# Transformer trunk: gated feed-forwards, convolutions and attention with cumulative gate bias

A Trainium2 kernel in raw Bass, and a series of changes to it. Each change is traced through the code, then its result is given.

The kernel runs a list of phases, each cut into groups of four weight units, with one instruction stream per engine and explicit semaphores between them. Each weight unit is split into a high part by the scalar engine (`split_hi`) and a low part by the vector engine (`split_lo`), and the tensor engine sums three partial products per operand pair into PSUM banks. `pair` phases form gated projections, `resid` phases but the last add a projection into `x` and prepare the next norm, and Pool sums the squares in `sq` for that norm. The attention phase builds scores in `bank[t % 3]` and adds cumulative gate terms through selector matmuls. Buffers such as `hid`, `sq` and the banks are reused, and counts on `x_new`, `sq_added`, `ylo_ready` and others say when each reuse may begin.

## The inputs

The reference program's inputs, by name, type and shape:

~~~text
x: float32 [1, 512, 1024]
ffn1_norm: float32 [2, 1024]
ffn1_w_gate: float32 [2, 1024, 2816]
ffn1_w_up: float32 [2, 1024, 2816]
ffn1_w_down: float32 [2, 2816, 1024]
mix_norm: float32 [2, 1024]
ffn2_norm: float32 [2, 1024]
ffn2_w_gate: float32 [2, 1024, 2816]
ffn2_w_up: float32 [2, 1024, 2816]
ffn2_w_down: float32 [2, 2816, 1024]
ev_w_in: float32 [1, 1024, 2568]
ev_b_f: float32 [1, 8]
ev_conv_w: float32 [1, 31, 512]
ev_conv_b: float32 [1, 512]
ev_conv_norm: float32 [1, 512]
ev_q_norm: float32 [1, 64]
ev_k_norm: float32 [1, 64]
ev_w_out: float32 [1, 1024, 1024]
od_w_in: float32 [1, 1024, 3072]
od_conv_w: float32 [1, 3, 1024]
od_w_out: float32 [1, 1024, 1024]
~~~

## The kernel

This version passes the check below. Parts that the changes do not touch are left out, as marked.

~~~python
import math
from contextlib import ExitStack
import concourse.bass as bass
from concourse import mybir
P = 128
BANKS = 8
EPS = 1e-6
MASKED = -1.0e30
class Phase:
    def __init__(self, kind, units, row_tiles, **more):
        self.kind, self.units, self.row_tiles = kind, units, row_tiles
        self.groups = units // 4
        self.norm = more.get("norm")
        self.next_norm = more.get("next_norm")
        self.gate = more.get("gate")
        self.source = more.get("source")
        self.weights = more.get("weights")
        self.factor = more.get("factor", 1.0)
        self.next = None
def plan(phases):
    unit = pair = gate_act = h = 0
    for n, ph in enumerate(phases):
# ... lines 23 to 33 left out
def trunk(nc, t_in, out):
    f32, f32r = mybir.dt.float32, mybir.dt.float32r
    ACT, ALU, AX = mybir.ActivationFunctionType, mybir.AluOpType, mybir.AxisListType
    x_in = t_in["x"]
    _, S, D = x_in.shape
    FF = t_in["ffn1_w_gate"].shape[2]
    CONV = t_in["ev_conv_w"].shape[2]
    TAPS = t_in["ev_conv_w"].shape[1]
    TAPS_C = t_in["od_conv_w"].shape[1]
    HEADS = t_in["ev_b_f"].shape[1]
    HD = t_in["ev_q_norm"].shape[1]
    ATT = HEADS * HD
    KD, KF, TB = D // P, FF // P, S // P
    CB, AB = CONV // P, ATT // P
    HALF = KF // 2
    QK = 2 * AB
# ... lines 50 to 71 left out
    A_GATE, QKP, VP, A_OUT = phases[2], phases[3], phases[4], phases[5]
    LAST = phases[-1]
    TOTAL = LAST.unit0 + LAST.units
# ... lines 75 to 80 left out
    def at(name, shape, dt, offset):
        return nc.alloc_sbuf_tensor_at(name, shape, dt, offset=offset)
    def own(name, shape, dt=f32):
        return at(name, shape, dt, room(4 * math.prod(shape[1:])))
    ROW = 4 * S
    SLOT = P * HALF
    x = own("x", [P, KD, S])
    XG = room(2 * KD * ROW)
    xg_hi, xg_lo = at("xg_hi", [P, KD, S], f32r, XG), at("xg_lo", [P, KD, S], f32r, XG + KD * ROW)
    H = room(2 * KF * ROW)
# ... lines 91 to 94 left out
    GATE, ACTED, SCALED, HID = room(2 * ROW), room(2 * ROW), room(ROW), room(ROW)
# ... lines 96 to 104 left out
    GAINS = 6 * KD
    V_CB, V_CN, V_OD = GAINS, GAINS + CB, GAINS + 2 * CB
    V_Q = V_OD + TAPS_C * KD
    NVEC = V_Q + 2
# ... lines 109 to 124 left out
    VAT = H + 4 * AB * ROW
    v_hi, v_lo = at("v_hi", [P, TB, ATT], f32r, VAT), at("v_lo", [P, TB, ATT], f32r, VAT + TB * ATT * 4)
    wf_hi, wf_lo = at("wf_hi", [P, KD, P], f32r, VAT), at("wf_lo", [P, KD, P], f32r, VAT + KD * P * 4)
    CAT = VAT + 2 * TB * ATT * 4
# ... lines 129 to 131 left out
    AIN = CAT + 2 * KD * ROW
# ... lines 133 to 135 left out
    a_rough, a_corr = at("a_rough", [P, S], f32, AIN + 2 * ROW), at("a_corr", [P, S], f32, AIN + 3 * ROW)
    a_nrm = at("a_nrm", [P, 2, S], f32, AIN)
    a_act = at("a_act", [P, 2, S], f32, AIN + 2 * ROW)
    head_fan = at("head_fan", [2 * HEADS, QK, P], f32, SCALED)
    qk_nrm = at("qk_nrm", [P, 2, S], f32, ACTED)
    lf = [at(f"lf{i}", [HEADS, S], f32, a) for i, a in enumerate((GATE, GATE + ROW, ACTED, ACTED + ROW, HID))]
    CP = P
    row_sel = at("row_sel", [CP, HEADS, P], f32r, GATE)
    cum_r, ncum_r = at("cum_r", [CP, S], f32r, SCALED), at("ncum_r", [CP, S], f32r, HID)
    probs = at("probs", [P, 2, S], f32, ACTED)
    pt_hi = [at(f"pt_hi{i}", [P, TB, S], f32r, XG + 2 * i * TB * ROW) for i in range(2)]
    pt_lo = [at(f"pt_lo{i}", [P, TB, S], f32r, XG + (2 * i + 1) * TB * ROW) for i in range(2)]
    y_hi, y_lo = at("y_hi", [P, KD, S], f32r, H), at("y_lo", [P, KD, S], f32r, H + KD * ROW)
# ... lines 149 to 153 left out
    STEPS = HEADS * TB + 5
    TAPS_A, TAPS_QK = [0, 9, 9, 9], [5] * QK
    left = TAPS * CB - sum(TAPS_A) - sum(TAPS_QK)
    TAPS_T = [2] * (left // 2) + [left % 2]
# ... lines 158 to 161 left out
    SRC = {"h": (h_hi, h_lo), "cat": (cat_hi, cat_lo), "y": (y_hi, y_lo)}
    def raws(ap):
        return ap.bitcast(f32)
    with ExitStack() as ctx:
        bank = [ctx.enter_context(nc.psum_tensor(f"bank{i}", [P, S], f32)) for i in range(BANKS)]
        def sem(name):
            return ctx.enter_context(nc.semaphore(name))
# ... lines 169 to 249 left out
        def _(pool):
            pool.memset(ident[:, :], 0.0).then_inc(consts_ready, 1)
            pool.memset(ones[:, :], 1.0).then_inc(consts_ready, 1)
            pool.memset(sq_sum[:, :], 0.0).then_inc(sq_cleared, 1)
            pool.wait_ge(consts_ready, 2)
            pool.affine_select(out=ident[:, :], in_=ident[:, :], compare_op=ALU.not_equal, fill=1.0, base=0,
                               pattern=[[-1, P]], channel_multiplier=1).then_inc(consts_ready, 1)
            pool.memset(head_sel[:, :, :], 0.0).then_inc(sel_ready, 1)
            pool.wait_ge(sel_ready, 1)
            for t in range(QK):
                for half in range(2):
                    pool.memset(head_sel[half * HD:(half + 1) * HD, t, 2 * t + half:2 * t + half + 1], 1.0)\
                        .then_inc(sel_ready, 1)
            pool.wait_ge(sel_ready, 1 + 2 * QK)
            pool.memset(raws(mask_r[:, :]), 0.0).then_inc(mask_cleared, 1)
            pool.wait_ge(mask_cleared, 1)
            pool.affine_select(out=mask_r[:, :], in_=raws(mask_r[:, :]), compare_op=ALU.is_ge, fill=MASKED, base=0,
                               pattern=[[-1, P]], channel_multiplier=1).then_inc(sel_ready, 1)
            def add_squares(norm):
                if norm:
                    pool.wait_ge(ssq_done, norm)
                    pool.memset(sq_sum[:, :], 0.0).then_inc(sq_cleared, 1)
                pool.wait_ge(sq_cleared, norm + 1)
                with pool.Fori(0, KD // 2) as g:
                    for half in range(2):
                        pool.wait_ge(sq_ready, g * 2 + (KD * norm + half + 1))
                        pool.tensor_tensor(sq_sum[:, :], sq_sum[:, :], sq[:, half, :], ALU.add)\
                            .then_inc(sq_added, 1)
                        pool.wait_ge(sq_added, g * 2 + (KD * norm + half + 1))
            def gates(ph):
                pool.wait_ge(rstd_ready, ph.norm + 1)
# ... lines 281 to 295 left out
            for ph in phases:
                if ph.norm == 0 and ph.kind == "pair":
                    add_squares(0)
                if ph is A_GATE:
                    pool.wait_ge(unit_done, ph.unit0)
                    pool.memset(raws(wf_hi[:, :, :]), 0.0).then_inc(wf_cleared, 1)
                    pool.memset(raws(wf_lo[:, :, :]), 0.0).then_inc(wf_cleared, 1)
                if ph.kind == "pair":
                    gates(ph)
# ... lines 305 to 309 left out
                if ph is A_GATE:
# ... lines 311 to 315 left out
                    pool.affine_select(out=view, in_=view, compare_op=ALU.not_equal, fill=1.0, base=0,
                                       pattern=[[-2, QK], [-1, 2], [0, HD]], channel_multiplier=1)\
                        .then_inc(fan_ready, 1)
                if ph is VP:
                    pool.wait_ge(qklo_ready, QK)
                    pool.memset(raws(row_sel[:, :, :]), 0.0).then_inc(rsel_step, 1)
                    pool.memset(raws(cum_r[:, :]), 0.0).then_inc(cum_cleared, 1)
                    pool.memset(raws(ncum_r[:, :]), 0.0).then_inc(cum_cleared, 1)
                    for n, off in enumerate(range(0, CP, 32)):
                        pool.wait_ge(rsel_step, n + 1)
                        pool.affine_select(out=row_sel[:, :, :], in_=raws(row_sel[:, :, :]), compare_op=ALU.not_equal,
                                           fill=1.0, base=-off, pattern=[[-1, HEADS], [0, P]],
                                           channel_multiplier=1).then_inc(rsel_ready if off == CP - 32 else rsel_step, 1)
                    pool.wait_ge(ssq_done, 2)
                    for b in range(1, CB):
                        pool.wait_ge(a_sq, b + 1)
                        if b > 1:
                            pool.wait_ge(a_added, b - 1)
                        first = sq[:, 0, :] if b == 1 else sq_sum[:, :]
                        pool.tensor_tensor(sq_sum[:, :], first, sq[:, b % 2, :], ALU.add).then_inc(a_added, 1)
                if ph.kind == "resid" and ph.next_norm is not None:
                    if ph is A_OUT:
                        pool.wait_ge(a_sum, 1)
                    add_squares(ph.next_norm)
        @block.scalar
        def _(act):
# ... lines 342 to 364 left out
            def split_hi(ph, g, u):
                if u >= 4 and isinstance(g, int) and g == ph.groups - 1:
                    ph, g, u = ph.next, 0, u - 4
                    if ph is None:
                        return
                n = ph.row_tiles * P
                i = ph.unit0 + u if not isinstance(g, int) else ph.unit0 + u + 4 * g
                if isinstance(g, int):
                    act.wait_ge(w_arrived[u % 4], 16 * (i // 4 + 1))
                    if i >= 2:
                        act.wait_ge(unit_done, i - 1)
                else:
                    act.wait_ge(w_arrived[u % 4], g * 16 + 16 * (i // 4 + 1))
                    act.wait_ge(unit_done, g * 4 + (i - 1))
                act.activation(w_hi[:, u % 2, 0:n], raw[:, u % 4, 0:n], ACT.Copy).then_inc(whi_ready, 1)
            def new_x(j, half, norm):
                act.wait_ge(x_new, j + (KD * norm + 1))
                if norm == 0:
                    act.wait_ge(sq_added, j - half)
                elif not isinstance(j, int) or KD * norm + j >= 2:
                    act.wait_ge(sq_added, j + (KD * norm - 1))
                one = bass.ds(j, 1)
                act.activation(xg_hi[:, one, :], x[:, one, :], ACT.Copy, scale=vec[:, bass.ds(j + norm * KD, 1)])\
                    .then_inc(xhi_ready, 1)
                act.activation(sq[:, half:half + 1, :], x[:, one, :], ACT.Square).then_inc(sq_ready, 1)
            def norm_root(ready, n, mean, out_root, done):
                act.wait_ge(ready, n)
                act.activation(out_root, mean, ACT.Sqrt).then_inc(done, 1)
            def pair(ph):
                def group(g):
                    first = isinstance(g, int) and g == 0
                    for u in range(4):
                        f, par = g * 2 + u // 2, u // 2
                        if not (first and u == 1):
                            split_hi(ph, g, u + 2)
                        if first and u == 0:
                            norm_root(mean_ready, ph.norm + 1, mean_sq[:, :], root[:, :], root_ready)
                            split_hi(ph, g, 3)
                        if u % 2 == 0 and ph.gate != "none":
                            func = ACT.Silu if ph.gate == "silu" else ACT.Sigmoid
                            act.wait_ge(gate_scaled, f + (ph.pair0 + 1))
                            if not first:
                                act.wait_ge(gate_ready, f + (ph.pair0 - 1))
                            act.activation(acted[:, par, :], gate[:, par, :], func).then_inc(gate_acted, 1)
                        if u % 2 == 1 and ph.gate == "silu":
                            act.wait_ge(pair_out, f + (ph.pair0 + 1))
                            act.activation(h_hi[:, bass.ds(f, 1), :], hid[:, :], ACT.Copy).then_inc(hhi_ready, 1)
                run_groups(act, ph, group)
            def run_groups(eng, ph, group):
                group(0)
                if ph.groups > 2:
                    with eng.Fori(1, ph.groups - 1) as g:
                        group(g)
                if ph.groups > 1:
                    group(ph.groups - 1)
            def resid(ph):
                per_tile = 2 if ph.row_tiles == HALF else 1
                def group(g):
                    for u in range(4):
                        split_hi(ph, g, u + 2)
                        if u % per_tile == per_tile - 1 and ph.next_norm is not None:
                            j = g * (4 // per_tile) + u // per_tile
                            new_x(j, (u // per_tile) % 2, ph.next_norm)
                        if ph is LAST and u % 2 == 1:
                            send(g * 2 + u // 2 - 1, 1 - u // 2)
                run_groups(act, ph, group)
                if ph is LAST:
                    send(KD - 1, 1)
                    for i in range(2):
                        act.wait_ge(out_sent[i], 16 * (KD // 2))
            def send(j, par):
                if isinstance(j, int):
                    if j < 0:
                        return
                    if j >= 2:
                        act.wait_ge(out_sent[par], 16 * (j // 2))
                else:
                    act.wait_ge(out_sent[par], (j - par) * 8)
                act.wait_ge(out_turned, j + 1)
                act.activation(out_rows[:, par, :, :], bank[6 + par][:, :].rearrange("p (t c) -> p t c", t=TB),
                               ACT.Copy).then_inc(out_staged, 1)
                act.wait_ge(out_staged, j + 1)
                act.dma_start(out[0].rearrange("(t p) d -> p t d", p=P)[:, :, bass.ds(j * P, P)],
                              out_rows[:, par, :, :]).then_inc(out_sent[par], 16)
            def attention(ph):
                for t in range(STEPS):
                    h, qb = t // TB, t % TB
                    if t < HEADS * TB:
                        n = (qb + 1) * P
                        act.wait_ge(max_ready, t + 1)
                        if t >= 2:
                            act.wait_ge(probs_turned, t - 1)
                        act.activation(probs[:, t % 2, 0:n], bank[t % 3][:, 0:n], ACT.Exp,
                                       bias=neg_max[:, t:t + 1], accum_out=row_sum[:, t:t + 1]).then_inc(exp_done, 1)
                    if 0 <= t - 2 < HEADS * TB:
                        tt = t - 2
                        h, qb = tt // TB, tt % TB
                        act.wait_ge(probs_turned, tt + 1)
                        if h >= 2:
                            act.wait_ge(pv_done, h - 1)
                        act.activation(pt_hi[h % 2][:, 0:qb + 1, qb * P:(qb + 1) * P],
                                       bank[4 + tt % 2][:, 0:(qb + 1) * P].rearrange("p (k q) -> p k q", q=P),
                                       ACT.Copy).then_inc(pthi_ready, 1)
                    if t >= 8 and (t - 8) % TB == 0:
                        h = (t - 8) // TB
                        p0 = (h % 2) * HD
                        act.wait_ge(pv_done, h + 1)
                        act.activation(cat_hi[p0:p0 + HD, CB + h // 2, :], bank[6 + h % 2][p0:p0 + HD, :], ACT.Copy)\
                            .then_inc(ohi_ready, 1)
                    for b in blocks_done_at(t):
                        act.wait_ge(conv_done, b + 1)
                        if b >= 2:
                            act.wait_ge(a_added, 1)
                        act.activation(sq[:, b % 2, :], conv[:, b, :], ACT.Square).then_inc(a_sq, 1)
                norm_root(am_ready, 1, a_mean[:, :], a_root[:, :], ar_ready)
                for b in range(CB):
                    act.wait_ge(a_scaled, b + 1)
                    if b >= 2:
                        act.wait_ge(alo_ready, b - 1)
                    act.activation(a_act[:, b % 2, :], a_nrm[:, b % 2, :], ACT.Silu,
                                   scale=vec[:, V_CN + b:V_CN + b + 1]).then_inc(a_acted, 1)
                    act.wait_ge(a_acted, b + 1)
                    act.activation(cat_hi[:, b, :], a_act[:, b % 2, :], ACT.Copy).then_inc(ahi_ready, 1)
            act.wait_ge(consts_ready, 3)
            act.activation(ident_r[:, :], ident[:, :], ACT.Copy).then_inc(identr_ready, 1)
            act.wait_ge(vec_ready, 2)
            act.activation(qk_gain[:, 0:1], vec[:, V_Q:V_Q + 1], ACT.Copy, scale=1.0 / math.sqrt(HD))\
                .then_inc(qgain_ready, 1)
            act.activation(qk_gain[:, 1:2], vec[:, V_Q + 1:V_Q + 2], ACT.Copy).then_inc(qgain_ready, 1)
            with act.Fori(0, KD // 2) as g:
                for half in range(2):
                    new_x(g * 2 + half, half, 0)
            split_hi(phases[0], 0, 0)
            split_hi(phases[0], 0, 1)
            for ph in phases:
                if ph.kind == "pair":
                    pair(ph)
                elif ph.kind == "resid":
                    resid(ph)
                elif ph.kind == "single":
                    for i in range(ph.units):
                        split_hi(ph, i // 4, i % 4 + 2)
                        act.wait_ge(y_out, i + 1)
                        act.activation(y_hi[:, i, :], hid[:, :], ACT.Copy).then_inc(yhi_ready, 1)
                elif ph.kind == "qk":
                    act.wait_ge(wf_arrived, 32)
                    act.wait_ge(wf_cleared, 2)
                    act.activation(wf_hi[:, :, 0:HEADS], wf_raw[:, :, :], ACT.Copy).then_inc(wfhi_ready, 1)
                    for i in range(ph.units):
                        split_hi(ph, i // 4, i % 4 + 2)
                        if i == 1:
                            act.wait_ge(lf_in, 1)
                            act.activation(lf[1][:, :], lf[0][:, :], ACT.Abs).then_inc(lf_abs, 1)
                            act.wait_ge(lf_abs, 1)
                            act.activation(lf[2][:, :], lf[1][:, :], ACT.Exp, scale=-1.0).then_inc(lf_exp, 1)
                            act.wait_ge(lf_exp, 1)
                            act.activation(lf[3][:, :], lf[2][:, :], ACT.Ln, bias=1.0).then_inc(lf_log, 1)
# ... lines 522 to 525 left out
                elif ph.kind == "v":
# ... lines 527 to 532 left out
                    for tb in range(TB):
                        act.wait_ge(col_ready, 1)
                        act.activation(v_hi[:, tb, :], bank[tb][:, :], ACT.Copy, scale=rstd_col[:, tb:tb + 1])\
                            .then_inc(vhi_ready, 1)
                    act.wait_ge(qgain_ready, 2)
                    for t in range(QK):
                        dst = q_hi if t < AB else k_hi
                        act.wait_ge(qk_scaled, t + 1)
                        act.activation(dst[:, t % AB, :], qk_nrm[:, t % 2, :], ACT.Copy,
                                       scale=qk_gain[:, t // AB:t // AB + 1]).then_inc(qkhi_ready, 1)
                    act.wait_ge(cum_cleared, 2)
                    for r in range(0, CP, HD):
                        act.activation(cum_r[r:r + HEADS, :], cum[:, :], ACT.Copy).then_inc(cumhi_ready, 1)
                        act.activation(ncum_r[r:r + HEADS, :], cum[:, :], ACT.Copy, scale=-1.0)\
                            .then_inc(cumhi_ready, 1)
                    attention(ph)
        @block.vector
        def _(dve):
            links = [0]
            def link(instruction):
                links[0] += 1
                instruction.then_inc(step, 1)
                dve.wait_ge(step, links[0])
            def run_groups(ph, group):
                group(0)
                if ph.groups > 2:
                    with dve.Fori(1, ph.groups - 1) as g:
                        group(g)
                if ph.groups > 1:
                    group(ph.groups - 1)
            def split_lo(ph, g, u):
                if u >= 4 and isinstance(g, int) and g == ph.groups - 1:
                    ph, g, u = ph.next, 0, u - 4
                    if ph is None:
                        return
                n = ph.row_tiles * P
                dve.wait_ge(whi_ready, g * 4 + (ph.unit0 + u + 1))
                dve.tensor_tensor(w_lo[:, u % 2, 0:n], raw[:, u % 4, 0:n], raws(w_hi[:, u % 2, 0:n]), ALU.subtract)\
                    .then_inc(wlo_ready, 1)
            def xg_low(j, norm):
                dve.wait_ge(xhi_ready, j + (KD * norm + 1))
                one = bass.ds(j, 1)
                dve.scalar_tensor_tensor(xg_lo[:, one, :], x[:, one, :], vec[:, bass.ds(j + norm * KD, 1)],
                                         raws(xg_hi[:, one, :]), ALU.mult, ALU.subtract).then_inc(xlo_ready, 1)
            def invert(mean, rough_, corr_, out_, size):
                link(dve.tensor_tensor(corr_, rough_, rough_, ALU.mult))
# ... lines 579 to 600 left out
            def pair(ph):
                def group(g):
                    first = isinstance(g, int) and g == 0
                    for u in range(4):
                        f, half = g * 2 + u // 2, u // 2
                        if not (first and u == 1):
                            split_lo(ph, g, u + 2)
                        if first and u == 0:
                            dve.wait_ge(ssq_done, ph.norm + 1)
                            dve.tensor_scalar(mean_sq[:, :], bank[6][:, :], 1.0 / D, EPS, ALU.mult, ALU.add)\
                                .then_inc(mean_ready, 1)
                            dve.wait_ge(root_ready, ph.norm + 1)
                            link(dve.reciprocal(rough[:, :], root[:, :]))
                            split_lo(ph, g, 3)
                            invert(mean_sq[:, :], rough[:, :], corr[:, :], rstd[:, :], D).then_inc(rstd_ready, 1)
                            dve.wait_ge(rstd_ready, ph.norm + 1)
                        dve.wait_ge(unit_done, g * 4 + (ph.unit0 + u + 1))
                        if u % 2 == 0:
                            dve.tensor_tensor(gate[:, half, :], bank[u][:, :], rstd[:, :], ALU.mult)\
                                .then_inc(gate_scaled, 1)
                            continue
                        dve.wait_ge(gate_ready, f + (ph.pair0 + 1))
                        if ph.gate == "silu":
                            dve.tensor_tensor(hid[:, :], bank[u][:, :], scaled[:, :], ALU.mult).then_inc(pair_out, 1)
                            dve.wait_ge(hhi_ready, f + (ph.h0 + 1))
                            one = bass.ds(f, 1)
                            dve.tensor_tensor(h_lo[:, one, :], hid[:, :].unsqueeze(1), raws(h_hi[:, one, :]),
                                              ALU.subtract).then_inc(hlo_ready, 1)
                        elif ph.gate == "sigmoid":
                            dve.tensor_tensor(a_in[:, f, :], bank[u][:, :], scaled[:, :], ALU.mult)\
                                .then_inc(pair_out, 1)
                            conv_taps(TAPS_A[f])
                        else:
                            c1, o1 = c_in[:, bass.ds(f, 1), :], c_out[:, bass.ds(f, 1), :]
                            dve.tensor_tensor(c1, bank[u][:, :].unsqueeze(1), scaled[:, :].unsqueeze(1), ALU.mult)\
                                .then_inc(pair_out, 1)
                            dve.wait_ge(pair_out, f + (ph.pair0 + 1))
                            for s in range(TAPS_C):
                                wk = vec[:, bass.ds(f + (V_OD + (TAPS_C - 1 - s) * KD), 1)]
                                if s == 0:
                                    op = dve.tensor_scalar(o1, c1, wk, None, ALU.mult)
                                else:
                                    o_, c_ = c_out[:, bass.ds(f, 1), s:S], c_in[:, bass.ds(f, 1), 0:S - s]
                                    op = dve.scalar_tensor_tensor(o_, c_, wk, o_, ALU.mult, ALU.add)
                                if s < TAPS_C - 1:
                                    op.then_inc(conv3_step, 1)
                                    dve.wait_ge(conv3_step, f * (TAPS_C - 1) + (s + 1))
                                else:
                                    op.then_inc(conv3_done, 1)
                run_groups(ph, group)
            def resid(ph):
                per_tile = 2 if ph.row_tiles == HALF else 1
                def group(g):
                    for u in range(4):
                        if u % per_tile == per_tile - 1:
                            j, half = g * (4 // per_tile) + u // per_tile, (u // per_tile) % 2
                            one = bass.ds(j, 1)
                            dve.wait_ge(unit_done, g * 4 + (ph.unit0 + u + 1))
                            ps = bank[4 + half][:, :].unsqueeze(1)
                            if ph is LAST:
                                if not isinstance(j, int) or j >= 2:
                                    dve.wait_ge(out_turned, j - 1)
                                dve.scalar_tensor_tensor(fin[:, half:half + 1, :], ps, ph.factor, x[:, one, :],
                                                         ALU.mult, ALU.add).then_inc(x_new, 1)
                            else:
                                dve.scalar_tensor_tensor(x[:, one, :], ps, ph.factor, x[:, one, :],
                                                         ALU.mult, ALU.add).then_inc(x_new, 1)
                        split_lo(ph, g, u + 2)
                        if u % per_tile == per_tile - 1 and ph is not LAST:
                            xg_low(j, ph.next_norm)
                run_groups(ph, group)
            def attention(ph):
                split_lo(ph, 0, 2)
                split_lo(ph, 0, 3)
                heads = slice(0, 2 * HEADS)
                dve.wait_ge(qk_sum, QK)
                dve.wait_ge(cum_ready, 1)
                dve.tensor_scalar(mean_sq[heads, :], bank[6][heads, :], 1.0 / HD, EPS, ALU.mult, ALU.add)\
                    .then_inc(qk_mean, 1)
                dve.wait_ge(qk_root, 1)
                link(dve.reciprocal(rough[heads, :], root[heads, :]))
                invert(mean_sq[heads, :], rough[heads, :], corr[heads, :], rstd[heads, :], HD).then_inc(qk_rstd, 1)
                split_lo(ph, 0, 4)
                split_lo(ph, 0, 5)
                for tb in range(TB):
                    dve.wait_ge(vhi_ready, tb + 1)
                    dve.scalar_tensor_tensor(v_lo[:, tb, :], bank[tb][:, :], rstd_col[:, tb:tb + 1],
                                             raws(v_hi[:, tb, :]), ALU.mult, ALU.subtract).then_inc(vlo_ready, 1)
                for t in range(QK):
                    lo, hi = (q_lo, q_hi) if t < AB else (k_lo, k_hi)
                    dve.wait_ge(qk_fanned, t + 1)
                    dve.tensor_tensor(qk_nrm[:, t % 2, :], qk_raw[:, t, :], bank[4 + t % 2][:, :], ALU.mult)\
                        .then_inc(qk_scaled, 1)
                    dve.wait_ge(qkhi_ready, t + 1)
                    dve.scalar_tensor_tensor(lo[:, t % AB, :], qk_nrm[:, t % 2, :], qk_gain[:, t // AB:t // AB + 1],
                                             raws(hi[:, t % AB, :]), ALU.mult, ALU.subtract).then_inc(qklo_ready, 1)
                dve.wait_ge(cumhi_ready, 2 * (CP // HD))
                for r in range(32, CP, HD):
                    dve.tensor_tensor(cum_r[r:r + HEADS, :], cum[:, :], raws(cum_r[0:HEADS, :]), ALU.subtract)\
                        .then_inc(cumlo_ready, 1)
                    dve.tensor_tensor(ncum_r[r:r + HEADS, :], raws(cum_r[0:HEADS, :]), cum[:, :], ALU.subtract)\
                        .then_inc(cumlo_ready, 1)
                for t in range(STEPS):
                    if t < HEADS * TB:
                        n = (t % TB + 1) * P
                        dve.wait_ge(scores_done, t + 1)
                        dve.tensor_reduce(neg_max[:, t:t + 1], bank[t % 3][:, 0:n], AX.X, ALU.max, negate=True)\
                            .then_inc(max_ready, 1)
# ... lines 709 to 715 left out
                    if 0 <= t - 2 < HEADS * TB:
# ... lines 717 to 720 left out
                        dve.tensor_tensor(pt_lo[h % 2][dst],
                                          bank[4 + tt % 2][:, 0:(qb + 1) * P].rearrange("p (k q) -> p k q", q=P),
                                          raws(pt_hi[h % 2][dst]), ALU.subtract).then_inc(ptlo_ready, 1)
                    if t >= 8 and (t - 8) % TB == 0:
                        h = (t - 8) // TB
                        p0 = (h % 2) * HD
                        dve.wait_ge(ohi_ready, h + 1)
                        dve.tensor_tensor(cat_lo[p0:p0 + HD, CB + h // 2, :], bank[6 + h % 2][p0:p0 + HD, :],
                                          raws(cat_hi[p0:p0 + HD, CB + h // 2, :]), ALU.subtract).then_inc(olo_ready, 1)
                    conv_taps(TAPS_T[t] if t < len(TAPS_T) else 0)
                dve.wait_ge(a_sum, 1)
# ... lines 732 to 745 left out
            with dve.Fori(0, KD // 2) as g:
                for half in range(2):
                    dve.wait_ge(x_turned, g * 2 + (half + 1))
                    dve.tensor_copy(x[:, bass.ds(g * 2 + half, 1), :], bank[4 + half][:, :].unsqueeze(1))\
                        .then_inc(x_new, 1)
# ... lines 751 to 753 left out
            for ph in phases:
                if ph.kind == "pair":
                    pair(ph)
                elif ph.kind == "resid":
                    resid(ph)
                elif ph.kind == "single":
                    for i in range(ph.units):
                        split_lo(ph, i // 4, i % 4 + 2)
                        dve.wait_ge(unit_done, ph.unit0 + i + 1)
                        dve.wait_ge(y_gated, i + 1)
                        if i:
                            dve.wait_ge(ylo_ready, i)
                        dve.tensor_tensor(hid[:, :], bank[i % 4][:, :], c_out[:, i, :], ALU.mult).then_inc(y_out, 1)
                        dve.wait_ge(yhi_ready, i + 1)
                        dve.tensor_tensor(y_lo[:, i, :], hid[:, :], raws(y_hi[:, i, :]), ALU.subtract)\
                            .then_inc(ylo_ready, 1)
                elif ph.kind == "qk":
                    dve.wait_ge(wfhi_ready, 1)
                    dve.tensor_tensor(wf_lo[:, :, 0:HEADS], wf_raw[:, :, :], raws(wf_hi[:, :, 0:HEADS]), ALU.subtract)\
                        .then_inc(wflo_ready, 1)
                    dve.wait_ge(col_done, 1)
# ... lines 775 to 796 left out
        def _(pe):
            def product(dst, a, b, start, stop):
                pe.matmul(dst, a[0], b[0], start=start, stop=False)
                pe.matmul(dst, a[0], b[1], start=False, stop=False)
                return pe.matmul(dst, a[1], b[0], start=False, stop=stop)
            def weights(ph, u):
                return [unit_view(ph, t, u % 2) for t in (w_hi, w_lo)]
            def run_groups(ph, group):
                group(0)
                if ph.groups > 1:
                    with pe.Fori(1, ph.groups) as g:
                        group(g)
            def projection(ph, g, u, wait_x=False):
                pe.wait_ge(wlo_ready, g * 4 + (ph.unit0 + u + 1))
                wh, wl = weights(ph, u)
                for k in range(KD):
                    if wait_x:
                        pe.wait_ge(xlo_ready, KD * ph.norm + k + 1)
                    last = product(bank[u][:, :], (wh[:, k, :], wl[:, k, :]), (xg_hi[:, k, :], xg_lo[:, k, :]),
                                   k == 0, k == KD - 1)
                last.then_inc(unit_done, 1)
            def pair(ph):
                def group(g):
                    first = isinstance(g, int) and g == 0
                    for u in range(4):
                        if not first:
                            pe.wait_ge((gate_scaled, pair_out)[u % 2], g * 2 + (ph.pair0 + u // 2 - 1))
                        projection(ph, g, u, wait_x=first and u == 0)
                        if first and u == 0:
                            pe.wait_ge(sq_added, KD * (ph.norm + 1))
                            pe.matmul(bank[6][:, :], ones[:, :], sq_sum[:, :], start=True, stop=True)\
                                .then_inc(ssq_done, 1)
                run_groups(ph, group)
            def resid(ph):
                per_tile = 2 if ph.row_tiles == HALF else 1
                hi, lo = SRC[ph.source]
                x0 = KD * ph.next_norm if ph is not LAST else X_LAST
                def group(g):
                    first = isinstance(g, int) and g == 0
                    for u in range(4):
                        pe.wait_ge(wlo_ready, g * 4 + (ph.unit0 + u + 1))
                        wh, wl = weights(ph, u)
                        j, half, part = g * (4 // per_tile) + u // per_tile, (u // per_tile) % 2, u % per_tile
                        if part == 0 and (not isinstance(j, int) or j >= 2):
                            pe.wait_ge(x_new, j + (x0 - 1))
                        order = list(range(ph.row_tiles))
                        if ph.source == "cat":
                            order = order[CB:] + order[:CB]
                        for n, k in enumerate(order):
                            kk = part * ph.row_tiles + k
                            if first and j == 0:
                                if ph.source == "h":
                                    pe.wait_ge(hlo_ready, phases[phases.index(ph) - 1].h0 + kk + 1)
                                elif ph.source == "y":
                                    pe.wait_ge(ylo_ready, kk + 1)
                                elif k >= CB:
                                    pe.wait_ge(olo_ready, 2 * (k - CB) + 2)
                                else:
                                    pe.wait_ge(alo_ready, k + 1)
                            last = product(bank[4 + half][:, :], (wh[:, k, :], wl[:, k, :]), (hi[:, kk, :], lo[:, kk, :]),
                                           part == 0 and n == 0, part == per_tile - 1 and n == len(order) - 1)
                        last.then_inc(unit_done, 1)
                        if ph is LAST and part == 1:
                            if half == 1 or not first:
                                turn_out(j - 1, 1 - half)
# ... lines 862 to 864 left out
            X_LAST = KD * 6
            def turn_out(j, half):
                pe.wait_ge(x_new, j + (X_LAST + 1))
                if not isinstance(j, int) or j >= 2:
# ... lines 869 to 873 left out
            def attention():
                def scores(t):
                    h, qb = t // TB, t % TB
                    n, p0, j = (qb + 1) * P, (h % 2) * HD, h // 2
                    dst, qs = bank[t % 3], slice(qb * P, (qb + 1) * P)
                    rows = slice(p0, p0 + HD)
                    if t >= 3:
                        pe.wait_ge(exp_done, t - 2)
                    product(dst[:, 0:n], (q_hi[rows, j, qs], q_lo[rows, j, qs]),
                            (k_hi[rows, j, 0:n], k_lo[rows, j, 0:n]), True, False)
                    pe.matmul(dst[:, 0:n], row_sel[rows, h, :], ncum_r[rows, 0:n], start=False, stop=False)
                    for kb in range(qb + 1):
                        pe.matmul(dst[:, kb * P:(kb + 1) * P], cum_r[rows, qs], row_sel[rows, h, :], start=False, stop=False)
                    pe.matmul(dst[:, qs], ident_r[:, :], mask_r[:, :], start=False, stop=True).then_inc(scores_done, 1)
                for t in range(STEPS):
                    if t < HEADS * TB:
                        scores(t)
                    if 0 <= t - 2 < HEADS * TB:
                        tt = t - 2
                        pe.wait_ge(probs_ready, tt + 1)
                        if tt >= 2:
                            pe.wait_ge(ptlo_ready, tt - 1)
                        for kb in range(tt % TB + 1):
                            last = pe.transpose(bank[4 + tt % 2][:, kb * P:(kb + 1) * P],
                                                probs[:, tt % 2, kb * P:(kb + 1) * P], ident[:, :])
                        last.then_inc(probs_turned, 1)
                    if t >= 7 and (t - 7) % TB == 0 and (t - 7) // TB < HEADS:
                        h = (t - 7) // TB
                        pe.wait_ge(ptlo_ready, TB * (h + 1))
                        if h >= 2:
                            pe.wait_ge(olo_ready, h - 1)
                        cols = slice((h // 2) * P, (h // 2 + 1) * P)
                        for kb in range(TB):
                            last = product(bank[6 + h % 2][:, kb * P:S], (v_hi[:, kb, cols], v_lo[:, kb, cols]),
                                           (pt_hi[h % 2][:, kb, kb * P:S], pt_lo[h % 2][:, kb, kb * P:S]),
                                           kb == 0, kb == TB - 1)
                        last.then_inc(pv_done, 1)
                pe.wait_ge(a_added, CB - 1)
                pe.matmul(bank[3][:, :], ones[:, :], sq_sum[:, :], start=True, stop=True).then_inc(a_sum, 1)
# ... lines 913 to 917 left out
            pe.wait_ge(vec_arrived, 16 * 15)
            pe.transpose(bank[7][:, 0:NVEC], vec_rows[:, :], ident[0:NVEC, 0:NVEC]).then_inc(vec_turned, 1)
            pe.wait_ge(conv_arrived, 16)
            pe.transpose(bank[6][:, 0:TAPS * CB], conv_rows[:, :], ident[0:TAPS * CB, 0:TAPS * CB])\
# ... lines 922 to 931 left out
            for ph in phases:
# ... lines 933 to 944 left out
                elif ph.kind == "qk":
# ... lines 946 to 948 left out
                    last.then_inc(col_done, 1)
                    pe.wait_ge(sel_ready, 2 + 2 * QK)
                    pe.wait_ge(identr_ready, 1)
                    for i in range(ph.units):
                        if i >= 4:
# ... lines 954 to 965 left out
                elif ph.kind == "v":
                    for u in range(ph.units):
                        pe.wait_ge(wlo_ready, ph.unit0 + u + 1)
                        wh, wl = weights(ph, u)
                        for tb in range(TB):
                            if u == 0:
                                pe.wait_ge(qk_out, QK - TB + tb + 1)
                            ts = slice(tb * P, (tb + 1) * P)
                            for k in range(2):
# ... lines 975 to 982 left out
                    pe.wait_ge(col_ready, 1)
                    for t in range(QK):
                        if t >= 2:
                            pe.wait_ge(qk_scaled, t - 1)
                        pe.matmul(bank[4 + t % 2][:, :], head_fan[:, t, :], rstd[0:2 * HEADS, :], start=True, stop=True)\
                            .then_inc(qk_fanned, 1)
                    pe.wait_ge(qklo_ready, QK)
                    pe.wait_ge(cumlo_ready, 2 * (CP // HD))
                    pe.wait_ge(rsel_ready, 1)
                    pe.wait_ge(vlo_ready, TB)
                    attention()
_INS = ["x", "ffn1_norm", "ffn1_w_gate", "ffn1_w_up", "ffn1_w_down", "mix_norm", "ffn2_norm", "ffn2_w_gate",
        "ffn2_w_up", "ffn2_w_down", "ev_w_in", "ev_b_f", "ev_conv_w", "ev_conv_b", "ev_conv_norm", "ev_q_norm",
        "ev_k_norm", "ev_w_out", "od_w_in", "od_conv_w", "od_w_out"]
def kernel(**inputs):
    import numpy as np
    from concourse import bacc
    from concourse.bass_utils import run_bass_kernel_spmd
    nc = bacc.Bacc("TRN2", target_bir_lowering=False, num_devices=1)
    arrays, t_in = {}, {}
    for name in _INS:
        a = np.ascontiguousarray(inputs[name])
        arrays[f"in_{name}"] = a
        t_in[name] = nc.dram_tensor(f"in_{name}", a.shape, mybir.dt.from_np(a.dtype), kind="ExternalInput").ap()
    out = nc.dram_tensor("out", inputs["x"].shape, mybir.dt.float32, kind="ExternalOutput").ap()
# ... lines 1008 to 1010 left out
~~~

## The check

Each version is built for the chip and then run in the instruction-level simulator with its race detector on. The run must end, and the outputs must be finite and agree with the reference within bounds. A version can fail by a data race (a PSUM bank conflict among them), a semaphore race, a deadlock, NaN or inf, wrong values, a read of memory that it has not written, or a refusal by the build. The simulator fills memory that was never written with NaN and refuses most reads of bytes that still belong to an earlier tile.

## Change 1, to the kernel above

This one passes the check and is taken as given; some later changes start from it.

~~~diff
--- before.py
+++ after.py
@@ -837,7 +837,7 @@
                         pe.wait_ge(wlo_ready, g * 4 + (ph.unit0 + u + 1))
                         wh, wl = weights(ph, u)
                         j, half, part = g * (4 // per_tile) + u // per_tile, (u // per_tile) % 2, u % per_tile
-                        if part == 0 and (not isinstance(j, int) or j >= 2):
+                        if part == 0 and (not first or j >= 2):
                             pe.wait_ge(x_new, j + (x0 - 1))
                         order = list(range(ph.row_tiles))
                         if ph.source == "cat":
~~~

## Change 2, to the kernel above

~~~diff
--- before.py
+++ after.py
@@ -761,8 +761,6 @@
                         split_lo(ph, i // 4, i % 4 + 2)
                         dve.wait_ge(unit_done, ph.unit0 + i + 1)
                         dve.wait_ge(y_gated, i + 1)
-                        if i:
-                            dve.wait_ge(ylo_ready, i)
                         dve.tensor_tensor(hid[:, :], bank[i % 4][:, :], c_out[:, i, :], ALU.mult).then_inc(y_out, 1)
                         dve.wait_ge(yhi_ready, i + 1)
                         dve.tensor_tensor(y_lo[:, i, :], hid[:, :], raws(y_hi[:, i, :]), ALU.subtract)\
~~~

The change removes the vector engine's wait on `ylo_ready` before it writes `hid` for the next tile of the "single" phase. Two things are to be checked: whether the subtraction into `y_lo` has read `hid` before the next multiply overwrites it, and whether the scalar engine's copy of `hid` into `y_hi` is complete by then through `yhi_ready`.

For each tile the vector engine multiplies `bank[i % 4]` by `c_out[:, i, :]` into the single buffer `hid`, waits for `yhi_ready`, and subtracts `y_hi[:, i, :]` from `hid` into `y_lo[:, i, :]`. The subtraction reads `hid`, and its increment goes to `ylo_ready`. Between the subtraction of tile 0 and the multiply of tile 1 stand `split_lo` with its wait on `whi_ready`, a wait on `unit_done` and one on `y_gated`. Unit 1, which `unit_done` counts here, uses a `w_lo` split before tile 0's subtraction was issued, so its end says nothing about that subtraction.

The Trainium skill's page "VectorE: DVE Perf Modes" calls the gap between two Vector instructions a start-to-start gap and no data-visibility fence. The multiply of tile 1 thus writes `hid` with nothing showing that tile 0's subtraction has read it.

The scalar engine's copy is covered: it increments `yhi_ready`, and the vector engine waits for `i + 1` there before the subtraction. The race lies between the two vector instructions on `hid`.

Verdict: it fails with a data race.

Result: the version failed with a data race.

~~~text
RaceCondition: Single-core race (core 0)
WRITE(hid_61) without proper synchronization with prior op READ(hid_61) which is DVE instruction #900, but this WRITE is only synchronized with DVE instructions through #899.
Prior Instruction I-4372 : DVE TensorTensor wait:S[yhi_ready]>=1 out=[dt.float32r@y_lo_121_set:[[4096, 128], [1, 512]]] in=[dt.float32@hid_61_set:[[512, 128], [1, 512]], dt.float32@y_hi_120_set:[[4096, 128], [1, 512]]] op=AluOpType.subtract  update:S[ylo_ready]++1
Current Instruction I-4377 : DVE TensorTensor wait:S[y_gated]>=2 out=[dt.float32@hid_61_set:[[512, 128], [1, 512]]] in=[dt.float32@bank1_set:[[512, 128], [1, 512]], dt.float32@c_out_123_set+512:[[4096, 128], [1, 512]]] op=AluOpType.mult  update:S[y_out]++1
~~~

## Change 3, on top of change 1

~~~diff
--- before.py
+++ after.py
@@ -139,7 +139,7 @@
     head_fan = at("head_fan", [2 * HEADS, QK, P], f32, SCALED)
     qk_nrm = at("qk_nrm", [P, 2, S], f32, ACTED)
     lf = [at(f"lf{i}", [HEADS, S], f32, a) for i, a in enumerate((GATE, GATE + ROW, ACTED, ACTED + ROW, HID))]
-    CP = P
+    CP = 64
     row_sel = at("row_sel", [CP, HEADS, P], f32r, GATE)
     cum_r, ncum_r = at("cum_r", [CP, S], f32r, SCALED), at("ncum_r", [CP, S], f32r, HID)
     probs = at("probs", [P, 2, S], f32, ACTED)
@@ -321,11 +321,11 @@
                     pool.memset(raws(row_sel[:, :, :]), 0.0).then_inc(rsel_step, 1)
                     pool.memset(raws(cum_r[:, :]), 0.0).then_inc(cum_cleared, 1)
                     pool.memset(raws(ncum_r[:, :]), 0.0).then_inc(cum_cleared, 1)
-                    for n, off in enumerate(range(0, CP, 32)):
+                    for n, off in enumerate((0, 32)):
                         pool.wait_ge(rsel_step, n + 1)
                         pool.affine_select(out=row_sel[:, :, :], in_=raws(row_sel[:, :, :]), compare_op=ALU.not_equal,
                                            fill=1.0, base=-off, pattern=[[-1, HEADS], [0, P]],
-                                           channel_multiplier=1).then_inc(rsel_ready if off == CP - 32 else rsel_step, 1)
+                                           channel_multiplier=1).then_inc((rsel_step, rsel_ready)[n], 1)
                     pool.wait_ge(ssq_done, 2)
                     for b in range(1, CB):
                         pool.wait_ge(a_sq, b + 1)
@@ -541,10 +541,8 @@
                         act.activation(dst[:, t % AB, :], qk_nrm[:, t % 2, :], ACT.Copy,
                                        scale=qk_gain[:, t // AB:t // AB + 1]).then_inc(qkhi_ready, 1)
                     act.wait_ge(cum_cleared, 2)
-                    for r in range(0, CP, HD):
-                        act.activation(cum_r[r:r + HEADS, :], cum[:, :], ACT.Copy).then_inc(cumhi_ready, 1)
-                        act.activation(ncum_r[r:r + HEADS, :], cum[:, :], ACT.Copy, scale=-1.0)\
-                            .then_inc(cumhi_ready, 1)
+                    act.activation(cum_r[0:HEADS, :], cum[:, :], ACT.Copy).then_inc(cumhi_ready, 1)
+                    act.activation(ncum_r[0:HEADS, :], cum[:, :], ACT.Copy, scale=-1.0).then_inc(cumhi_ready, 1)
                     attention(ph)
         @block.vector
         def _(dve):
@@ -694,12 +692,11 @@
                     dve.wait_ge(qkhi_ready, t + 1)
                     dve.scalar_tensor_tensor(lo[:, t % AB, :], qk_nrm[:, t % 2, :], qk_gain[:, t // AB:t // AB + 1],
                                              raws(hi[:, t % AB, :]), ALU.mult, ALU.subtract).then_inc(qklo_ready, 1)
-                dve.wait_ge(cumhi_ready, 2 * (CP // HD))
-                for r in range(32, CP, HD):
-                    dve.tensor_tensor(cum_r[r:r + HEADS, :], cum[:, :], raws(cum_r[0:HEADS, :]), ALU.subtract)\
-                        .then_inc(cumlo_ready, 1)
-                    dve.tensor_tensor(ncum_r[r:r + HEADS, :], raws(cum_r[0:HEADS, :]), cum[:, :], ALU.subtract)\
-                        .then_inc(cumlo_ready, 1)
+                dve.wait_ge(cumhi_ready, 2)
+                dve.tensor_tensor(cum_r[32:32 + HEADS, :], cum[:, :], raws(cum_r[0:HEADS, :]), ALU.subtract)\
+                    .then_inc(cumlo_ready, 1)
+                dve.tensor_tensor(ncum_r[32:32 + HEADS, :], raws(cum_r[0:HEADS, :]), cum[:, :], ALU.subtract)\
+                    .then_inc(cumlo_ready, 1)
                 for t in range(STEPS):
                     if t < HEADS * TB:
                         n = (t % TB + 1) * P
@@ -761,8 +758,6 @@
                         split_lo(ph, i // 4, i % 4 + 2)
                         dve.wait_ge(unit_done, ph.unit0 + i + 1)
                         dve.wait_ge(y_gated, i + 1)
-                        if i:
-                            dve.wait_ge(ylo_ready, i)
                         dve.tensor_tensor(hid[:, :], bank[i % 4][:, :], c_out[:, i, :], ALU.mult).then_inc(y_out, 1)
                         dve.wait_ge(yhi_ready, i + 1)
                         dve.tensor_tensor(y_lo[:, i, :], hid[:, :], raws(y_hi[:, i, :]), ALU.subtract)\
@@ -817,7 +812,7 @@
                 last.then_inc(unit_done, 1)
             def pair(ph):
                 def group(g):
-                    first = isinstance(g, int) and g == 0
+                    first = isinstance(g, int)
                     for u in range(4):
                         if not first:
                             pe.wait_ge((gate_scaled, pair_out)[u % 2], g * 2 + (ph.pair0 + u // 2 - 1))
@@ -832,7 +827,7 @@
                 hi, lo = SRC[ph.source]
                 x0 = KD * ph.next_norm if ph is not LAST else X_LAST
                 def group(g):
-                    first = isinstance(g, int) and g == 0
+                    first = isinstance(g, int)
                     for u in range(4):
                         pe.wait_ge(wlo_ready, g * 4 + (ph.unit0 + u + 1))
                         wh, wl = weights(ph, u)
@@ -881,9 +876,9 @@
                         pe.wait_ge(exp_done, t - 2)
                     product(dst[:, 0:n], (q_hi[rows, j, qs], q_lo[rows, j, qs]),
                             (k_hi[rows, j, 0:n], k_lo[rows, j, 0:n]), True, False)
-                    pe.matmul(dst[:, 0:n], row_sel[rows, h, :], ncum_r[rows, 0:n], start=False, stop=False)
+                    pe.matmul(dst[:, 0:n], row_sel[:, h, :], ncum_r[:, 0:n], start=False, stop=False)
                     for kb in range(qb + 1):
-                        pe.matmul(dst[:, kb * P:(kb + 1) * P], cum_r[rows, qs], row_sel[rows, h, :], start=False, stop=False)
+                        pe.matmul(dst[:, kb * P:(kb + 1) * P], cum_r[:, qs], row_sel[:, h, :], start=False, stop=False)
                     pe.matmul(dst[:, qs], ident_r[:, :], mask_r[:, :], start=False, stop=True).then_inc(scores_done, 1)
                 for t in range(STEPS):
                     if t < HEADS * TB:
@@ -987,7 +982,7 @@
                         pe.matmul(bank[4 + t % 2][:, :], head_fan[:, t, :], rstd[0:2 * HEADS, :], start=True, stop=True)\
                             .then_inc(qk_fanned, 1)
                     pe.wait_ge(qklo_ready, QK)
-                    pe.wait_ge(cumlo_ready, 2 * (CP // HD))
+                    pe.wait_ge(cumlo_ready, 2)
                     pe.wait_ge(rsel_ready, 1)
                     pe.wait_ge(vlo_ready, TB)
                     attention()
~~~

The change halves `row_sel`, `cum_r` and `ncum_r` to 64 partitions read whole by `scores`, adjusts their semaphore counts, drops a `ylo_ready` wait and shortens two tests of `first`. Two things are to be checked: whether heads of both parities add each cumulative term exactly once into `bank[t % 3]`, and whether `hid` is rewritten only after the subtraction into `y_lo` has read it.

`scores` sets `p0 = (h % 2) * HD`, with `HD` 64, so `product` reads partitions 0-63 for even heads and 64-127 for odd ones. The selector matmuls now read partitions 0-63 for every head. There `row_sel` holds ones at rows `h` and `32 + h`, and `cum_r` holds the high part at `h` and the low part at `32 + h`, so each term is added once.

An odd head, however, uses the row tile at 64 in `product` and the row tile at 0 in the next `pe.matmul`. Both are 64-row tiles, both write `dst`, which is `bank[t % 3]`, on all partitions, and no wait stands between them. The Trainium skill's page "PSUM — Partial Sum Buffer" says that such writes to one bank and quadrant collide. Head 1, at `t` equal to `TB`, is the first.

`hid` is unguarded too: without the `ylo_ready` wait the next multiply may overwrite it under the subtraction. That comes later: `attention` belongs to `VP`, `phases[4]`, and the pair, `single` and residual phases of `y` do not fit before `A_GATE`, `phases[2]`.

Verdict: it fails with a data race.

Result: the version failed with a data race.

~~~text
PsumBankConflict: PSUM bank conflict (core 0): PE WRITE(bank1) and the earlier PE WRITE(bank1) both use PSUM bank 1, partitions 0-31, and nothing orders them: the earlier instruction is PE instruction #2181 and engine PE is only synchronized with PE instructions through #2166. PSUM collision: two Tensor Engine matmuls from different row tiles (stationary operands at SBUF partitions 64 and 0, tiling mode 64x128) write the same PSUM bank quadrant (partitions 0-127 and 0-127) without ordering. The PE array runs different row tiles of one tiling mode concurrently; on trn2 this is NRT error 1004 (PSUM_COLLISION) at 4 or more fp32 columns per matmul and silently wrong sums at 1-2 columns. Order the two with a semaphore wait, or put them on different banks. (neuron-cc's scheduler fences such pairs, in a pass concourse does not run; Tile serializes the accesses to each PSUM bank.)
[cut]
~~~

## Change 4, to the kernel above

~~~diff
--- before.py
+++ after.py
@@ -379,9 +379,7 @@
                 act.activation(w_hi[:, u % 2, 0:n], raw[:, u % 4, 0:n], ACT.Copy).then_inc(whi_ready, 1)
             def new_x(j, half, norm):
                 act.wait_ge(x_new, j + (KD * norm + 1))
-                if norm == 0:
-                    act.wait_ge(sq_added, j - half)
-                elif not isinstance(j, int) or KD * norm + j >= 2:
+                if not isinstance(j, int) or KD * norm + j >= 2:
                     act.wait_ge(sq_added, j + (KD * norm - 1))
                 one = bass.ds(j, 1)
                 act.activation(xg_hi[:, one, :], x[:, one, :], ACT.Copy, scale=vec[:, bass.ds(j + norm * KD, 1)])\
@@ -409,13 +407,15 @@
                         if u % 2 == 1 and ph.gate == "silu":
                             act.wait_ge(pair_out, f + (ph.pair0 + 1))
                             act.activation(h_hi[:, bass.ds(f, 1), :], hid[:, :], ACT.Copy).then_inc(hhi_ready, 1)
-                run_groups(act, ph, group)
-            def run_groups(eng, ph, group):
-                group(0)
-                if ph.groups > 2:
-                    with eng.Fori(1, ph.groups - 1) as g:
+                run_groups(ph, group)
+            def run_groups(ph, group):
+                peeled = 2 if ph is LAST else 1
+                for g in range(min(peeled, ph.groups)):
+                    group(g)
+                if ph.groups - 1 > peeled:
+                    with act.Fori(peeled, ph.groups - 1) as g:
                         group(g)
-                if ph.groups > 1:
+                if ph.groups > peeled:
                     group(ph.groups - 1)
             def resid(ph):
                 per_tile = 2 if ph.row_tiles == HALF else 1
@@ -427,7 +427,7 @@
                             new_x(j, (u // per_tile) % 2, ph.next_norm)
                         if ph is LAST and u % 2 == 1:
                             send(g * 2 + u // 2 - 1, 1 - u // 2)
-                run_groups(act, ph, group)
+                run_groups(ph, group)
                 if ph is LAST:
                     send(KD - 1, 1)
                     for i in range(2):
@@ -491,7 +491,9 @@
             act.activation(qk_gain[:, 0:1], vec[:, V_Q:V_Q + 1], ACT.Copy, scale=1.0 / math.sqrt(HD))\
                 .then_inc(qgain_ready, 1)
             act.activation(qk_gain[:, 1:2], vec[:, V_Q + 1:V_Q + 2], ACT.Copy).then_inc(qgain_ready, 1)
-            with act.Fori(0, KD // 2) as g:
+            new_x(0, 0, 0)
+            new_x(1, 1, 0)
+            with act.Fori(1, KD // 2) as g:
                 for half in range(2):
                     new_x(g * 2 + half, half, 0)
             split_hi(phases[0], 0, 0)
~~~

The change peels the first two `new_x` calls and, for `LAST`, a second group out of the scalar engine's loops, and gives all norms one `sq_added` wait. Two things are to be checked: whether each half of `sq` has been added by `add_squares` before `new_x` overwrites it, and whether `run_groups` runs every group once, with `send` waiting on the right `out_sent` counts.

`new_x` overwrites `sq[:, half]` with `half` equal to `j % 2`, so the square replaced is that of tile `j - 2`; in `A_OUT`, tiles 0 and 1 replace squares of `conv`, and no wait there changes. `add_squares` adds the tiles in order and increments `sq_added` once each; tile `j - 2` is added at count `KD * norm + j - 1`. That is the count now awaited for every norm: 1 for tile 2 of norm 0, 2 for tile 3, and `KD - 1` for tile 0 of norm 1. Tiles 0 and 1 of norm 0 wait for no `sq_added` count and replace nothing. With the peeled calls, `act.Fori(1, KD // 2)` covers every tile once.

`run_groups` calls the groups below `peeled`, loops from `peeled` through `ph.groups - 2`, and ends with `ph.groups - 1` only if `ph.groups > peeled`, so each group runs once. Group 1 of `LAST` now sends tiles 1 and 2 as integers. Tile 1 needs no `out_sent`; tile 2 waits for `out_sent[0]` at 16, the transfer of tile 0. For a register, `(j - par) * 8` equals `16 * (j // 2)`, since `par` is `j % 2`. Every reuse of `out_rows` is covered.

Verdict: it passes the check.

Result: the version passed the check.

## Change 5, on top of change 4

~~~diff
--- before.py
+++ after.py
@@ -379,7 +379,9 @@
                 act.activation(w_hi[:, u % 2, 0:n], raw[:, u % 4, 0:n], ACT.Copy).then_inc(whi_ready, 1)
             def new_x(j, half, norm):
                 act.wait_ge(x_new, j + (KD * norm + 1))
-                if not isinstance(j, int) or KD * norm + j >= 2:
+                if norm == 0:
+                    act.wait_ge(sq_added, j - half)
+                elif not isinstance(j, int) or KD * norm + j >= 2:
                     act.wait_ge(sq_added, j + (KD * norm - 1))
                 one = bass.ds(j, 1)
                 act.activation(xg_hi[:, one, :], x[:, one, :], ACT.Copy, scale=vec[:, bass.ds(j + norm * KD, 1)])\
~~~

The change gives `new_x` a separate wait for norm 0, on `sq_added` reaching `j - half`, beside the peeled calls and the loop from 1. Two things are to be checked: whether Pool can reach each awaited `sq_added` count from squares the scalar engine has already issued, and whether that count covers the last read of the `sq` half about to be overwritten.

In the version it starts from, `new_x(0, 0, 0)` and `new_x(1, 1, 0)` precede `act.Fori(1, KD // 2)`, which calls `new_x(g * 2 + half, half, 0)`. With the new branch `j - half` is 0 for both peeled calls, and any semaphore value meets that. In trip `g` both calls wait for `2 * g`; trip 1 waits for 2. Pool reaches that count by adding tiles 0 to `2 * g - 1`, whose squares were issued by the peeled calls and the earlier trips. Its adds wait for `sq_cleared`, raised by its own opening memset, for `sq_ready` of the same tile, and for its own preceding add. None needs a later square, so no circle closes.

Tile `j` overwrites the half last read by the add of tile `j - 2`, which brings `sq_added` to `j - 1`. An even tile waits for `j`, one more than needed, and an odd tile for `j - 1`, exactly that add. Tiles 2 and 3 need 1 and 2, and both wait for 2. Later norms take the `elif`, whose count `j + (KD * norm - 1)` is the same add.

Verdict: it passes the check.

Result: the version passed the check.

## Change 6, on top of change 1

~~~diff
--- before.py
+++ after.py
@@ -881,9 +881,9 @@
                         pe.wait_ge(exp_done, t - 2)
                     product(dst[:, 0:n], (q_hi[rows, j, qs], q_lo[rows, j, qs]),
                             (k_hi[rows, j, 0:n], k_lo[rows, j, 0:n]), True, False)
-                    pe.matmul(dst[:, 0:n], row_sel[rows, h, :], ncum_r[rows, 0:n], start=False, stop=False)
+                    pe.matmul(dst[:, 0:n], row_sel[:, h, :], ncum_r[:, 0:n], start=False, stop=False)
                     for kb in range(qb + 1):
-                        pe.matmul(dst[:, kb * P:(kb + 1) * P], cum_r[rows, qs], row_sel[rows, h, :], start=False, stop=False)
+                        pe.matmul(dst[:, kb * P:(kb + 1) * P], cum_r[:, qs], row_sel[:, h, :], start=False, stop=False)
                     pe.matmul(dst[:, qs], ident_r[:, :], mask_r[:, :], start=False, stop=True).then_inc(scores_done, 1)
                 for t in range(STEPS):
                     if t < HEADS * TB:
~~~

The change makes the selector matmuls in `scores` read all partitions of `row_sel`, `cum_r` and `ncum_r` instead of the head's `rows`. Two things are to be checked: whether every partition now read has been written before the matmuls start, and whether the sum over those partitions adds the high and low parts of each cumulative term exactly once.

`row_sel`, `cum_r` and `ncum_r` have `CP` = 128 partitions, and Pool clears all three whole. The scalar engine waits for `cum_cleared` at 2 and then writes the high parts at `r` = 0 and 64, four increments of `cumhi_ready`. The vector engine waits for those four and writes the low parts at 32 and 96, four increments of `cumlo_ready`. The tensor engine waits for `2 * (CP // HD)`, which is 4, and for `rsel_ready`, raised by the last selector pass. Every partition read is written by then.

The four `affine_select` passes, at `off` 0, 32, 64 and 96, put ones at rows `h`, `32 + h`, `64 + h` and `96 + h` of `row_sel`. In `cum_r` and `ncum_r` those rows hold high, low, high and low part. The slice `rows` took 64 partitions, one high and one low. A sum over all 128 gives each term twice, so the score of a query and a key receives `2 * (cum[q] - cum[k])`. The query's share cancels in the softmax, but the key's differs along the row, so the attention weights are wrong.

Verdict: it gives wrong values.

Result: the version gave wrong values.

~~~text
output 0 (1, 512, 1024): relative error 1.015e-01 (under 2e-2 is asked for); farthest at (0, 266, 649): -5.808274745941162 for 4.9397053718566895
~~~
